# A change to a kernel

A Trainium2 kernel in Tile for eight cores. Each change is traced through the code before it is run; then its result is given, and at the end why.

## The inputs

From the reference program:

~~~python
D_MODEL = 1024
BATCH = 1
SEQ = 1024
DEPTH = 2
SB_HEADS = 8
SB_HEAD_DIM = 64
SB_WIDTH = SB_HEADS * SB_HEAD_DIM
RET_HEADS = 4
RET_HEAD_DIM = 128
RET_WIDTH = RET_HEADS * RET_HEAD_DIM
EVEN_IN = 3 * SB_WIDTH + 4 * RET_WIDTH
GLA_HEADS = 4
GLA_DK = 128
GLA_DV = 256
GLA_K_WIDTH = GLA_HEADS * GLA_DK
GLA_V_WIDTH = GLA_HEADS * GLA_DV
GLA_GATE_RANK = 16
GLA_GATE_TAU = 16.0
ODD_IN = 2 * GLA_K_WIDTH + 2 * GLA_V_WIDTH + GLA_GATE_RANK
D_FF = 2816
CONV_WIDTH = 3
Q_BLOCK = 128
RET_CHUNK = 128
GLA_CHUNK = 64
ROPE_BASE = 10000.0
EPS = 1e-6
N_EVEN = (DEPTH + 1) // 2
N_ODD = DEPTH // 2
kernel_name = "hybrid_stickbreak_retention_gla_convffn"
_drawn_inputs = setup_float32
def setup_float32(seed: int = 0) -> dict:
    key = jax.random.key(0)
    ks = jax.random.split(key, 20)
    f32 = jnp.float32
    def nrm(k, shape, scale):
        return jax.random.normal(k, shape, f32) * scale
    return {
        'x': nrm(ks[0], (BATCH, SEQ, D_MODEL), 1.0),
        'mix_norm_g': 1.0 + nrm(ks[1], (DEPTH, D_MODEL), 0.02),
        'even_w_in': nrm(ks[2], (N_EVEN, D_MODEL, EVEN_IN), D_MODEL ** -0.5),
        'sb_q_gain': 1.0 + nrm(ks[3], (N_EVEN, SB_HEAD_DIM), 0.02),
        'sb_k_gain': 1.0 + nrm(ks[4], (N_EVEN, SB_HEAD_DIM), 0.02),
        'ret_out_gain': 1.0 + nrm(ks[5], (N_EVEN, RET_HEAD_DIM), 0.02),
        'even_w_out': nrm(ks[6], (N_EVEN, SB_WIDTH + RET_WIDTH, D_MODEL), (SB_WIDTH + RET_WIDTH) ** -0.5),
        'odd_w_in': nrm(ks[7], (N_ODD, D_MODEL, ODD_IN), D_MODEL ** -0.5),
        'gla_w_alpha': nrm(ks[8], (N_ODD, GLA_GATE_RANK, GLA_K_WIDTH), GLA_GATE_RANK ** -0.5),
        'gla_b_alpha': nrm(ks[9], (N_ODD, GLA_K_WIDTH), 0.1),
        'gla_out_gain': 1.0 + nrm(ks[10], (N_ODD, GLA_DV), 0.02),
        'odd_w_out': nrm(ks[11], (N_ODD, GLA_V_WIDTH, D_MODEL), GLA_V_WIDTH ** -0.5),
        'ffn_norm_g': 1.0 + nrm(ks[12], (DEPTH, D_MODEL), 0.02),
        'ffn_w_up': nrm(ks[13], (DEPTH, D_MODEL, 2 * D_FF), D_MODEL ** -0.5),
        'ffn_conv_w': nrm(ks[14], (DEPTH, CONV_WIDTH, D_FF), CONV_WIDTH ** -0.5),
        'ffn_conv_b': nrm(ks[15], (DEPTH, D_FF), 0.01),
        'ffn_w_down': nrm(ks[16], (DEPTH, D_FF, D_MODEL), D_FF ** -0.5),
    }
def setup_float32(seed=0):
    import zlib
    import numpy as np
    out = dict(_drawn_inputs(seed))
    spreads = {}
    factors = {'sb_q_gain': 8.0,
     'sb_k_gain': 8.0,
     'ret_out_gain': 4.598,
     'gla_b_alpha': 2.909,
     'gla_out_gain': 6.198,
     'ffn_norm_g': 2.784,
     'ffn_conv_b': 7.837}
    for name, (base, spread) in spreads.items():
        noise = np.random.default_rng([zlib.crc32(name.encode()), seed]).standard_normal(out[name].shape)
        drawn = base * np.exp(spread * noise) if base else spread * noise
        out[name] = __import__('jax').numpy.asarray(drawn.astype(out[name].dtype))
    for name, factor in factors.items():
        out[name] = (out[name] * factor).astype(out[name].dtype)
    return out
def setup_inputs():
    return {k: jnp.asarray(v).astype(jnp.bfloat16) for k, v in setup_float32(0).items()}
~~~

## The kernel

This version passes the check below. Parts that the changes do not touch are left out, as marked.

~~~python
import numpy as np
import concourse.bass as bass
from concourse import mybir
from concourse.masks import make_identity
A = mybir.AluOpType
AF = mybir.ActivationFunctionType
BF = mybir.dt.bfloat16
F32 = mybir.dt.float32
G = [list(range(8))]
ALL = ("core_a", "core_b", "hbm")
def input_shard_spec():
    return {
# ... lines 13 to 19 left out
def _tables(nc):
# ... lines 21 to 25 left out
    cs = np.stack([lay(np.cos(ang)), lay(np.sin(ang))], axis=1).astype(np.float32)
# ... lines 27 to 34 left out
def kernel(tc, ins, outs):
    nc = tc.nc
    pid = nc.sync.partition_id()
    half = pid // 2
    odd = pid % 2
    cs_d, gam_d = _tables(nc)
    from contextlib import ExitStack
    with ExitStack() as es:
        cst = es.enter_context(tc.sbuf_pool(name="cst", bufs=1))
        wts = es.enter_context(tc.sbuf_pool(name="wts", bufs=1))
        act = es.enter_context(tc.sbuf_pool(name="act", bufs=2))
        hp = es.enter_context(tc.sbuf_pool(name="hp", bufs=4))
        ps = es.enter_context(tc.psum_pool(name="ps", bufs=2))
        def bank(tag, dt=F32):
# ... lines 49 to 55 stand in the diff
        cw = cst.tile([8, 352], BF, name="cw")
        mg = ins["mix_norm_g"]
        dma(out=vec0[:], in_=mg[0].rearrange("(k p) -> k p", p=128))
        xin = [hbuf().rearrange("p (t u) c -> p t (u c)", t=4) for _ in range(2)]
        xd = ins["x"][0].rearrange("(t p) c -> p t c", p=128)
        we = ins["even_w_in"][0].rearrange("(k p) c -> p k c", p=128)
        wqkv = wts.tile([128, 8, 192], BF, name="wqkv")
        for t in range(4):
# ... lines 64 to 71 stand in the diff
        dma(out=gB[:, 2], in_=ins["ret_out_gain"][0:1, bass.ds(odd * 64, 64)].to_broadcast([128, 64]))
        gam = cst.tile([128, 24], F32, name="gam")
        dma(out=gam[:], in_=gam_d[bass.ds(pid, 1), :, :].rearrange("o p c -> p (o c)"))
        w1 = wts.tile([128, 8, 448], BF, name="w1")
        dma(out=w1[:, :, 0:128], in_=we[:, :, bass.ds(half * 128 + 1536, 128)])
        dma(out=w1[:, :, 128:256], in_=we[:, :, bass.ds(half * 128 + 2048, 128)])
# ... lines 78 to 91 stand in the diff
        nc.vector.memset(lnscale[:], float(np.log(128.0**-0.5)))
        mneg = cst.tile([128, 128], BF, name="mneg")
        nc.gpsimd.memset(mneg[:], 0.0)
        nc.gpsimd.affine_select(
            out=mneg[:], in_=mneg[:], compare_op=A.is_gt, fill=-1e30, base=0, pattern=[[-1, 128]], channel_multiplier=1
        )
        zer = cst.tile([128, 1024], BF, name="zer")
        nc.gpsimd.memset(zer[:], 0.0)
        def rsqrt_pool(out, in_, scale):
            nc.gpsimd.tensor_scalar(out=out, in0=in_, scalar1=scale, scalar2=1e-6, op0=A.mult, op1=A.add)
            nc.gpsimd.tensor_tensor(out=out, in0=out, in1=mhalf[:, 0 : out.shape[1]], op=A.pow)
        def causal(ap):
            nc.gpsimd.affine_select(
                out=ap, in_=ap, compare_op=A.is_ge, fill=0.0, base=0, pattern=[[0, 4], [1, 128]], channel_multiplier=-1
            )
        g0T = cst.tile([128, 8], F32, name="g0T")
# ... lines 108 to 113 stand in the diff
        ss0 = cst.tile([128, 8], F32, name="ss0")
        rstd0 = cst.tile([128, 8], F32, name="rstd0")
        scv = cst.tile([128, 8], F32, name="scv")
        xT = [None, None]
        qT = sp.tile([128, 1024], BF, name="qT")
        kT = sp.tile([128, 1024], BF, name="kT")
        vsb = sp.tile([128, 8, 64], BF, name="vsb")
        ssq = cst.tile([128, 16], F32, name="ssq")
        rq_ = cst.tile([128, 16], F32, name="rq_")
        def prep(h):
            xT[h] = hbuf()
            for j in range(4):
                t = h * 4 + j
                junk = sp.tile([128, 1024], BF, name="junk")
                nc.scalar.activation(out=junk[:], in_=xin[h][:, j], func=AF.Square, accum_out=ss0[:, t : t + 1])
                pt = bank("T", BF)
                for k in range(8):
                    nc.tensor.transpose(pt[:, k * 128 : (k + 1) * 128], xin[h][:, j, k * 128 : (k + 1) * 128], ident[:])
                nc.vector.tensor_tensor(
                    out=xT[h][:, :, j * 128 : (j + 1) * 128],
                    in0=pt[:].rearrange("p (k q) -> p k q", k=8),
                    in1=g0T[:].unsqueeze(2).to_broadcast([128, 8, 128]),
                    op=A.mult,
                )
            sl = slice(h * 4, h * 4 + 4)
            rsqrt_pool(rstd0[:, sl], ss0[:, sl], 1.0 / 1024)
            nc.gpsimd.tensor_tensor(out=scv[:, sl], in0=rstd0[:, sl], in1=gam[:, 8 + h * 4 : 12 + h * 4], op=A.mult)
        def projB(h):
            qk = sp.tile([128, 4, 2, 64], F32, name="qk")
            for b in range(2):
                pb = bank("M")
# ... lines 145 to 155 left out
                pbv = pb[:, 0:384].rearrange("p (t d) -> p t d", t=2)
                nc.vector.tensor_tensor(
                    out=qk[:, b * 2 : b * 2 + 2].rearrange("p t a d -> p t (a d)"),
                    in0=pbv[:, :, 0:128],
                    in1=rstd0[:, t : t + 2].unsqueeze(2).to_broadcast([128, 2, 128]),
                    op=A.mult,
                )
                nc.vector.tensor_tensor(
                    out=vsb[:, t : t + 2],
                    in0=pbv[:, :, 128:192],
                    in1=rstd0[:, t : t + 2].unsqueeze(2).to_broadcast([128, 2, 64]),
# ... lines 167 to 173 stand in the diff
            rsqrt_pool(rq_[:, s8], ssq[:, s8], 1.0 / 64)
            qg = sp.tile([128, 4, 2, 64], F32, name="qg")
            nc.vector.tensor_tensor(
                out=qg[:], in0=qk[:], in1=gB[:, 0:2].unsqueeze(1).to_broadcast([128, 4, 2, 64]), op=A.mult
            )
            qgv = qg[:].rearrange("p t a d -> p (t a) d")
            nc.vector.tensor_tensor(
                out=qgv, in0=qgv, in1=rq_[:, s8].unsqueeze(2).to_broadcast([128, 8, 64]), op=A.mult
            )
            qc = sp.tile([128, 4, 4, 64], BF, name="qc")
            nc.vector.tensor_copy(out=qc[:, :, 0], in_=qg[:, :, 0])
            nc.gpsimd.tensor_copy(out=qc[:, :, 2], in_=qg[:, :, 1])
            nc.gpsimd.tensor_copy(out=qc[:, :, 3], in_=qg[:, :, 1])
            nc.vector.tensor_tensor(out=qc[:, :, 1], in0=qg[:, :, 0], in1=qc[:, :, 0], op=A.subtract)
            for a, dst in enumerate((qT, kT)):
                pt = bank("T", BF)
                for j in range(4):
                    nc.tensor.transpose(
                        pt[:, j * 128 : (j + 1) * 128],
                        qc[:, j, 2 * a : 2 * a + 2].rearrange("p a d -> p (a d)"),
                        ident[:],
                    )
                nc.vector.tensor_copy(out=dst[:, h * 512 : (h + 1) * 512], in_=pt[:, 0:512])
        rqkg = [None, None]
        rv = sp.tile([128, 8, 128], BF, name="rv")
        def projA(t):
            h, j = t // 4, t % 4
            if j == 0:
                rqkg[h] = wk.tile([128, 4, 320], BF, name="rqkg")
            pb = bank("M")
# ... lines 204 to 211 left out
            nc.scalar.activation(out=rqkg[h][:, j], in_=pb[:, 0:320], func=AF.Copy, scale=rstd0[:, t : t + 1])
            nc.scalar.activation(out=rv[:, t], in_=pb[:, 320:448], func=AF.Copy, scale=scv[:, t : t + 1])
        mixtok = act.tile([128, 8, 128], BF, name="mixtok")
        sbt = {}
        def sb1(i):
            W = (i + 1) * 128
            om = wk.tile([128, 1024], F32, name="om")
            bt = wk.tile([128, 1024], BF, name="bt")
            ex = wk.tile([128, 1026], BF, name="ex")
            for c in range(0, W, 512):
                n = min(512, W - c)
                last = c + n == W
                pz = bank("Z")
# ... lines 225 to 231 left out
                if last:
                    nc.tensor.matmul(pz[:, n - 128 : n], lhsT=ident[:], rhs=mneg[:], start=False, stop=True)
                nc.scalar.activation(out=om[:, c : c + n], in_=pz[:, 0:n], func=AF.Sigmoid, scale=-0.125)
                nc.scalar.activation(out=bt[:, c : c + n], in_=pz[:, 0:n], func=AF.Sigmoid, scale=0.125)
            nc.gpsimd.memset(ex[:, W + 1 : W + 2], 1.0)
            nc.vector.tensor_tensor_scan(
# ... lines 238 to 241 left out
                op0=A.mult,
                op1=A.add,
            )
            eng = nc.vector if i % 2 else nc.gpsimd
            eng.tensor_tensor(out=bt[:, 0:W], in0=bt[:, 0:W], in1=ex[:, 2 : W + 2], op=A.mult)
            sbt[i] = bt
        def sb2(i):
            W = (i + 1) * 128
            w = sbt[i]
            pt = bank("T", BF)
            for b in range(i + 1):
                nc.tensor.transpose(pt[:, b * 128 : (b + 1) * 128], w[:, b * 128 : (b + 1) * 128], ident[:])
            wT = wk.tile([128, 1024], BF, name="wT")
            nc.vector.tensor_copy(out=wT[:, 0:W], in_=pt[:, 0:W])
            po = bank("O")
# ... lines 257 to 261 left out
        cs = sp.tile([128, 2, 8, 64], F32, name="cs")
        rT = sp.tile([128, 2, 1024], BF, name="rT")
        stb = sp.tile([128, 8, 128], BF, name="stb")
        sso = cst.tile([128, 8], F32, name="sso")
        rso = cst.tile([128, 8], F32, name="rso")
        stp = [None]
        def ret(h):
            gs = slice(h * 4, h * 4 + 4)
            x = rqkg[h]
            sg = sp.tile([128, 4, 64], F32, name="sg")
            nc.scalar.activation(out=sg[:], in_=x[:, :, 256:320], func=AF.Sigmoid)
            nc.gpsimd.tensor_tensor(out=sg[:], in0=sg[:], in1=x[:, :, 256:320], op=A.mult)
            nc.gpsimd.tensor_tensor(
                out=sg[:], in0=sg[:], in1=gB[:, 2:3].to_broadcast([128, 4, 64]), op=A.mult
            )
            rro = sp.tile([128, 2, 4, 128], BF, name="rro")
# ... lines 278 to 285 stand in the diff
                eng.tensor_tensor(out=tb[:], in0=xa, in1=sb, op=A.mult)
                eng.tensor_tensor(out=rro[:, a, :, 0:64], in0=ta[:, :, 0], in1=tb[:, :, 1], op=A.subtract)
                eng.tensor_tensor(out=rro[:, a, :, 64:128], in0=ta[:, :, 1], in1=tb[:, :, 0], op=A.add)
                pt = bank("T", BF)
                for j in range(4):
                    nc.tensor.transpose(pt[:, j * 128 : (j + 1) * 128], rro[:, a, j], ident[:])
                nc.vector.tensor_copy(out=rT[:, a, h * 512 : (h + 1) * 512], in_=pt[:, 0:512])
            pc = bank("Z")
            ns = 4 if h == 0 else 3
            for j in range(ns):
                n = h * 4 + j
                nc.tensor.matmul(pc[:, j * 128 : (j + 1) * 128], lhsT=rro[:, 1, j], rhs=rv[:, n], start=True, stop=True)
            for j in range(ns):
                n = h * 4 + j
                st = wk.tile([128, 128], F32, name="st")
# ... lines 301 to 303 left out
                else:
                    nc.vector.tensor_tensor(out=st[:], in0=pj, in1=stp[0][:], op=A.add)
                nc.gpsimd.tensor_copy(out=stb[:, n + 1], in_=st[:])
                stp[0] = st
            pa = bank("Z")
# ... lines 309 to 312 left out
                )
            aT = sp.tile([128, 4, 128], BF, name="aT")
            nc.scalar.activation(out=aT[:].rearrange("p t q -> p (t q)"), in_=pa[:], func=AF.Copy)
            causal(aT[:])
            po = bank("O")
            for j in range(4):
                n = h * 4 + j
                js = slice(j * 128, (j + 1) * 128)
                nc.tensor.matmul(po[:, js], lhsT=aT[:, j], rhs=rv[:, n], start=True, stop=(n == 0))
                if n > 0:
# ... lines 323 to 331 stand in the diff
            for j in range(4):
                n = h * 4 + j
                nc.vector.scalar_tensor_tensor(
                    out=mixtok[:, n, 64:128],
                    in0=po[:, j * 128 : j * 128 + 64],
                    scalar=rso[:, n : n + 1],
                    in1=sg[:, j],
                    op0=A.mult,
                    op1=A.mult,
# ... lines 341 to 355 stand in the diff
            dma(out=cw[l * 4 + 3 : l * 4 + 4, :], in_=ins["ffn_conv_b"][l : l + 1, :])
        wo0 = wts.tile([128, 8, 128], BF, name="wo0")
        wov = ins["even_w_out"][0].rearrange("(s r p) c -> s p r c", s=2, p=64)
# ... lines 359 to 365 stand in the diff
                dma(out=wup[l][:, k : k + 4, 0:352], in_=wu[:, k : k + 4, bass.ds(pid * 352, 352)])
                dma(out=wup[l][:, k : k + 4, 352:704], in_=wu[:, k : k + 4, bass.ds(pid * 352 + 2816, 352)])
            wdn[l] = wts.tile([128, 3, 8, 128], BF, name=f"wdn{l}")
            wd = ins["ffn_w_down"][l].rearrange("(r q) c -> q r c", q=352)
# ... lines 370 to 376 stand in the diff
        dma(out=w3[:, :, 128:256], in_=wod[:, :, bass.ds(pid * 128 - odd * 256 + 1152, 128)])
        dma(out=w3[:, :, 256:384], in_=wod[:, :, bass.ds(pid * 128 + 2048, 128)])
        dma(out=w3[:, :, 384:400], in_=wod[:, :, 3072:3088])
        w4 = wts.tile([128, 8, 256], BF, name="w4")
        dma(out=w4[:, :, 0:128], in_=wod[:, :, bass.ds(half * 128, 128)])
        dma(out=w4[:, :, 128:256], in_=wod[:, :, bass.ds(half * 128 + 512, 128)])
        wal = wts.tile([16, 128], BF, name="wal")
# ... lines 384 to 390 stand in the diff
        def small_prep():
            pt = bank("T", BF)
            for t in range(8):
                nc.tensor.transpose(pt[:, t * 128 : (t + 1) * 128], xown[:, t], ident[:])
            nc.vector.tensor_copy(out=res[:], in_=pt[:])
            pv = bank("T", BF)
            nc.tensor.transpose(pv[:, 0:4], vec[:], ident[0:4, 0:4])
            nc.vector.tensor_copy(out=vT[:], in_=pv[:, 0:4])
            pt = bank("T", BF)
            for t in range(3):
                n = 128 if t < 2 else 96
                nc.tensor.transpose(pt[0:n, t * 8 : t * 8 + 8], cw[:, t * 128 : t * 128 + n], ident[0:8, 0:8])
            for t in range(3):
                n = 128 if t < 2 else 96
                nc.vector.tensor_copy(out=cT[0:n, t], in_=pt[0:n, t * 8 : t * 8 + 8])
# ... lines 406 to 493 stand in the diff
                            pu[0:n, :],
                            lhsT=wup[l][:, k, 352 + t * 128 : 352 + t * 128 + n],
                            rhs=hall[:, k],
                            start=(k == 0),
# ... lines 498 to 506 stand in the diff
                    n = 128 if t < 2 else 96
                    for r in range(8):
                        nc.tensor.matmul(
                            pd[:],
                            lhsT=wdn[l][0:n, t, r, :],
                            rhs=actall[0:n, t, r],
                            start=(t == 0 and r == 0),
                            stop=(t == 2 and r == 7),
                        )
# ... lines 516 to 521 stand in the diff
            sb1(i)
            projA(i)
            if i > 0:
                sb2(i - 1)
        sb2(3)
# ... lines 527 to 532 stand in the diff
            projA(i)
            if i > 4:
                sb2(i - 1)
# ... lines 536 to 579 stand in the diff
                    nc.tensor.matmul(
                        pb[:, 0:400],
                        lhsT=hall[:, k, t * 128 : (t + 1) * 128],
                        rhs=w3[:, k, :],
                        start=(k == 0),
# ... lines 585 to 599 stand in the diff
            nc.vector.tensor_scalar(out=mn[:], in0=pa[:], scalar1=vT[:, 3:4], scalar2=0.0, op0=A.add, op1=A.min)
            nc.vector.tensor_tensor_scan(
                out=gc[:, hs],
                data0=mn[:],
                data1=ew[:],
                initial=0.0 if h == 0 else gc[:, 511:512],
# ... lines 606 to 612 stand in the diff
                    nc.tensor.matmul(
                        pb[:], lhsT=w4[:, k, a * 128 : (a + 1) * 128], rhs=hall[:, k], start=(k == 0), stop=(k == 7)
                    )
                nc.vector.tensor_tensor(out=qkf[:, a], in0=pb[:], in1=rb[:], op=A.mult)
            lo, hi = (0, 3) if h == 0 else (3, 7)
            nc.vector.tensor_tensor(
                out=dd[:, lo:hi], in0=gcv[:, lo + 1 : hi + 1, 63], in1=gcv[:, lo:hi, 63], op=A.subtract
            )
            nc.scalar.activation(out=dd[:, lo:hi], in_=dd[:, lo:hi], func=AF.Exp, scale=1.0 / 16)
            dm = sp.tile([128, 4, 128], F32, name="dm")
            ep = sp.tile([128, 512], F32, name="ep")
            em = sp.tile([128, 512], F32, name="em")
            nc.vector.tensor_tensor(
                out=dm[:], in0=gcv[:, gs], in1=gcv[:, gs, 63:64].to_broadcast([128, 4, 128]), op=A.subtract
            )
            dmf = dm[:].rearrange("p n c -> p (n c)")
            nc.scalar.activation(out=ep[:], in_=dmf, func=AF.Exp, scale=1.0 / 16, bias=lnscale[:])
            nc.scalar.activation(out=em[:], in_=dmf, func=AF.Exp, scale=-1.0 / 16)
            rT2 = sp.tile([128, 2, 512], BF, name=f"rT2{h}")
            nc.vector.tensor_tensor(out=rT2[:, 1], in0=qkf[:, 1], in1=em[:], op=A.mult)
            nc.vector.tensor_tensor(out=rT2[:, 0], in0=qkf[:, 0], in1=ep[:], op=A.mult)
            ktok = sp.tile([128, 4, 128], BF, name="ktok")
            pt = bank("T", BF)
            for t in range(4):
# ... lines 637 to 643 stand in the diff
            pa = bank("Z")
            for j in range(4):
                cl = slice(j * 128, (j + 1) * 128)
                nc.tensor.matmul(pa[:, cl], lhsT=rT2[:, 1, cl], rhs=rT2[:, 0, cl], start=True, stop=True)
            aT = sp.tile([128, 4, 128], BF, name="aT1")
            nc.scalar.activation(out=aT[:].rearrange("p t q -> p (t q)"), in_=pa[:], func=AF.Copy)
            causal(aT[:])
            Sc = [None] * 4
            for j in range(4):
                n = h * 4 + j
                if n > 0:
                    Sc[j] = wk.tile([128, 256], BF, name="Sc", bufs=4)
                    nc.vector.tensor_scalar(
                        out=Sc[j][:], in0=Tp[0][:], scalar1=dd[:, n - 1 : n], scalar2=None, op0=A.mult
# ... lines 658 to 660 left out
                pc = bank("Z")
                nc.tensor.matmul(pc[:, 0:256], lhsT=ktok[:, j], rhs=vg[:, j, 0:256], start=True, stop=True)
                Tn = wk.tile([128, 256], F32, name="Tn")
                if n == 0:
                    nc.vector.tensor_copy(out=Tn[:], in_=pc[:, 0:256])
                else:
                    nc.vector.scalar_tensor_tensor(
                        out=Tn[:], in0=Tp[0][:], scalar=dd[:, n - 1 : n], in1=pc[:, 0:256], op0=A.mult, op1=A.add
                    )
                Tp[0] = Tn
            for j in range(0, 4, 2):
                po = bank("O")
                for jj in range(2):
                    n = h * 4 + j + jj
                    js = slice(jj * 256, (jj + 1) * 256)
                    nc.tensor.matmul(po[:, js], lhsT=aT[:, j + jj], rhs=vg[:, j + jj, 0:256], start=True, stop=(n == 0))
# ... lines 677 to 684 left out
                    sq = wk.tile([128, 256], BF, name="sq1")
                    nc.scalar.activation(out=sq[:], in_=po[:, js], func=AF.Square, accum_out=ss1[:, n : n + 1])
                n = h * 4 + j
                rsqrt_pool(rs1[:, n : n + 2], ss1[:, n : n + 2], 1.0 / 256)
                for jj in range(2):
                    nc.vector.scalar_tensor_tensor(
                        out=mixtok1[:, n + jj],
                        in0=po[:, jj * 256 : jj * 256 + 128],
                        scalar=rs1[:, n + jj : n + jj + 1],
                        in1=sr_[:, j + jj],
                        op0=A.mult,
                        op1=A.mult,
                    )
        hm = [None, None]
        for h in range(2):
            gla(h, *hn[h])
# ... lines 701 to 726 stand in the diff
~~~

## The check

Each version is built for the chip and then run in the instruction-level simulator with its race detector on. The run must end, and the outputs must be finite and agree with the reference within bounds. A version can fail by a data race, a semaphore race, a deadlock, NaN or inf, wrong values, a read of memory that it has not written, or a refusal by the build. The simulator fills memory that was never written with NaN and refuses most reads of bytes that still belong to an earlier tile. Tile gives a tile its slot at its first write; tiles of one tag take their slots in the order in which the code first writes them, while other ready work may be reordered; a deadlock over slots is found when the kernel is built. The race detector takes semaphore waits and drains, with what follows from them, as order. Queue order serves between TensorE's matmuls and transposes, except in the row-tile case below; on another engine it does not order a compute instruction's write after an earlier compute instruction's read, whatever the distance. It also counts as data races, when nothing orders them, two engines on one PSUM bank and 32-partition quadrant, reads included; two matmuls from different row tiles of one tiling mode into one bank and quadrant; and two Pool instructions in which different Q7 cores both read or both write the same 16 partitions, the cores being counted from each operand's start partition. A wait on an engine's compute instruction covers its earlier compute instructions. Most reads of SBUF or PSUM bytes last written under another tensor's name are refused, padding included.

## Change 1, to the kernel above

~~~diff
--- before.py
+++ after.py
@@ -49,7 +49,11 @@
             bufs = {"M": 3, "Z": 2, "T": 2, "O": 1}[tag]
             return ps.tile([128, 512] if dt == F32 else [128, 1024], dt, tag=tag, name="bk", bufs=bufs)
         def hbuf():
-            return hp.tile([128, 8, 512], BF, tag="hh", name="hh")
+            t = hp.tile([128, 4160], BF, tag="hh", name="hh")
+            return t[:, 0:4096].rearrange("p (r c) -> p r c", r=8)
+        def hbuf_ss():
+            t = hp.tile([128, 4160], BF, tag="hh", name="hh")
+            return t[:].rearrange("p (r c) -> p r c", r=8)
         dma = nc.sync.dma_start
         vec0 = cst.tile([8, 128], BF, name="vec0")
         vec = cst.tile([4, 128], BF, name="vec")
@@ -64,8 +68,6 @@
             dma(out=xin[0][:, t], in_=xd[:, t])
         for j in range(3):
             dma(out=wqkv[:, :, j * 64 : j * 64 + 64], in_=we[:, :, bass.ds(pid * 64 + j * 512, 64)])
-        for t in range(4):
-            dma(out=xin[1][:, t], in_=xd[:, t + 4])
         gB = cst.tile([128, 3, 64], BF, name="gB")
         dma(out=gB[:, 0], in_=ins["sb_q_gain"][0:1, :].to_broadcast([128, 64]))
         dma(out=gB[:, 1], in_=ins["sb_k_gain"][0:1, :].to_broadcast([128, 64]))
@@ -78,14 +80,12 @@
         dma(out=w1[:, :, 256:320], in_=we[:, :, bass.ds(pid * 64 + 3072, 64)])
         dma(out=w1[:, :, 320:384], in_=we[:, :, bass.ds(pid * 64 + 2560, 64)])
         dma(out=w1[:, :, 384:448], in_=we[:, :, bass.ds(pid * 64 - odd * 128 + 2624, 64)])
+        for t in range(4):
+            dma(out=xin[1][:, t], in_=xd[:, t + 4])
         ident = cst.tile([128, 128], BF, name="ident")
         make_identity(nc, ident[:])
         ones_c = cst.tile([128, 1], BF, name="ones_c")
         nc.vector.memset(ones_c[:], 1.0)
-        meanw = cst.tile([8, 128], F32, name="meanw")
-        nc.vector.memset(meanw[:], 1.0 / 1024)
-        eps = cst.tile([128, 1], F32, name="eps")
-        nc.vector.memset(eps[:], 1e-6)
         mhalf = cst.tile([128, 16], F32, name="mhalf")
         nc.vector.memset(mhalf[:], -0.5)
         lnscale = cst.tile([128, 1], F32, name="lnscale")
@@ -108,6 +108,8 @@
         pv = bank("T", BF)
         nc.tensor.transpose(pv[:, 0:8], vec0[:], ident[0:8, 0:8])
         nc.vector.tensor_copy(out=g0T[:], in_=pv[:, 0:8])
+        ffa = es.enter_context(tc.sbuf_pool(name="ffa", bufs=1))
+        fwk = es.enter_context(tc.sbuf_pool(name="fwk", bufs=2))
         scope = ExitStack()
         sp = scope.enter_context(tc.sbuf_pool(name="l0", bufs=1, reuse_waits="tile"))
         wk = scope.enter_context(tc.sbuf_pool(name="l0w", bufs=2, reuse_waits="tile"))
@@ -167,7 +169,7 @@
                     op=A.mult,
                 )
             qv = qk[:].rearrange("p t a d -> p (t a) d")
-            sq = sp.tile([128, 8, 64], F32, name="sqk")
+            sq = sp.tile([128, 8, 64], F32, name="sqo")
             nc.scalar.activation(out=sq[:], in_=qv, func=AF.Square)
             s8 = slice(h * 8, h * 8 + 8)
             nc.vector.tensor_reduce(out=ssq[:, s8], in_=sq[:], axis=mybir.AxisListType.X, op=A.add)
@@ -278,8 +280,8 @@
             for a in range(2):
                 eng = nc.vector if a == 0 else nc.gpsimd
                 xa = x[:, :, a * 128 : a * 128 + 128].rearrange("p t (u d) -> p t u d", u=2)
-                ta = sp.tile([128, 4, 2, 64], F32, name=f"ta{a}")
-                tb = sp.tile([128, 4, 2, 64], F32, name=f"tb{a}")
+                ta = sp.tile([128, 4, 2, 64], F32, name="ta")
+                tb = sp.tile([128, 4, 2, 64], F32, name="tb")
                 cb = cs[:, 0, gs].unsqueeze(2).to_broadcast([128, 4, 2, 64])
                 sb = cs[:, 1, gs].unsqueeze(2).to_broadcast([128, 4, 2, 64])
                 eng.tensor_tensor(out=ta[:], in0=xa, in1=cb, op=A.mult)
@@ -323,9 +325,10 @@
                     nc.tensor.matmul(
                         po[:, js], lhsT=rT[:, 0, n * 128 : (n + 1) * 128], rhs=stb[:, n], start=False, stop=True
                     )
-            sq = sp.tile([128, 4, 128], F32, name="sqo")
+            sq = sp.tile([128, 8, 64], F32, name="sqo")
             nc.scalar.activation(out=sq[:].rearrange("p t q -> p (t q)"), in_=po[:], func=AF.Square)
-            nc.vector.tensor_reduce(out=sso[:, gs], in_=sq[:], axis=mybir.AxisListType.X, op=A.add)
+            nc.vector.tensor_reduce(
+                out=sso[:, gs], in_=sq[:].rearrange("p (t a) q -> p t (a q)", a=2), axis=mybir.AxisListType.X, op=A.add)
             nc.gpsimd.tensor_tensor(out=sso[:, gs], in0=sso[:, gs], in1=gam[:, 16 + h * 4 : 20 + h * 4], op=A.mult)
             rsqrt_pool(rso[:, gs], sso[:, gs], 1.0)
             nc.gpsimd.tensor_tensor(out=rso[:, gs], in0=rso[:, gs], in1=gam[:, h * 4 : 4 + h * 4], op=A.mult)
@@ -341,15 +344,13 @@
                 )
         prep(0)
         projB(0)
-        prep(1)
-        projB(1)
         dma(out=cs[:], in_=cs_d[:])
         dma(out=vec[0:1, :], in_=mg[1:2, bass.ds(pid * 128, 128)])
         dma(out=vec[1:3, :], in_=ins["ffn_norm_g"][:, :])
         dma(out=vec[3:4, :], in_=ins["gla_b_alpha"][:, bass.ds(half * 128, 128)])
         gB1 = cst.tile([128, 128], BF, name="gB1")
         dma(out=gB1[:], in_=ins["gla_out_gain"][0:1, bass.ds(odd * 128, 128)].to_broadcast([128, 128]))
-        xown = sp.tile([128, 8, 128], BF, name="junk")
+        xown = sp.tile([128, 8, 128], BF, name="xown")
         dma(out=xown[:], in_=xd[:, :, bass.ds(pid * 128, 128)])
         for l in range(2):
             dma(out=cw[l * 4 : l * 4 + 3, :], in_=ins["ffn_conv_w"][l])
@@ -359,7 +360,7 @@
         dma(out=wo0[0:64], in_=wov[0])
         dma(out=wo0[64:128], in_=wov[1])
         wup, wdn = [None, None], [None, None]
-        def load_ffn(l):
+        def load_ffn(l, wts):
             wup[l] = wts.tile([128, 8, 704], BF, name=f"wup{l}")
             wu = ins["ffn_w_up"][l].rearrange("(k p) c -> p k c", p=128)
             for k in range(0, 8, 4):
@@ -370,7 +371,7 @@
             for t in range(3):
                 n = 128 if t < 2 else 96
                 dma(out=wdn[l][0:n, t], in_=wd[t * 128 : t * 128 + n])
-        load_ffn(0)
+        load_ffn(0, wts)
         wod = ins["odd_w_in"][0].rearrange("(k p) c -> p k c", p=128)
         w3 = wts.tile([128, 8, 400], BF, name="w3")
         dma(out=w3[:, :, 0:128], in_=wod[:, :, bass.ds(pid * 128 + 1024, 128)])
@@ -384,7 +385,6 @@
         dma(out=wal[:], in_=ins["gla_w_alpha"][0, :, bass.ds(half * 128, 128)])
         wo1 = wts.tile([128, 8, 128], BF, name="wo1")
         dma(out=wo1[:], in_=ins["odd_w_out"][0].rearrange("(r p) c -> p r c", p=128))
-        load_ffn(1)
         res = act.tile([128, 1024], BF, name="res", bufs=1)
         vT = cst.tile([128, 4], F32, name="vT")
         cT = cst.tile([128, 3, 8], F32, name="cT")
@@ -406,88 +406,105 @@
         def mix_gather(h, mixtok):
             dst = hbuf()
             mixT = act.tile([128, 512], BF, name="mixT")
-            with tc.collective(replica_groups=G, shared_outs=[dst[:]], sems=1) as cc:
+            with tc.collective(replica_groups=G, shared_outs=[dst], sems=1, stream=h) as cc:
                 pt = bank("T", BF)
                 for j in range(4):
                     nc.tensor.transpose(pt[:, j * 128 : (j + 1) * 128], mixtok[:, h * 4 + j], ident[:])
                 nc.vector.tensor_copy(out=mixT[:], in_=pt[:, 0:512])
-                inc = cc.remote_dma_broadcast_einops(dst[:], mixT[:], remote_sem=cc.sems[0], repeat="R p f -> S p R f")
-                cc.wait_inc(cc.sems[0], inc, acquire=[dst[:]])
+                inc = cc.remote_dma_broadcast_einops(dst, mixT[:], remote_sem=cc.sems[0], repeat="R p f -> S p R f")
+                cc.wait_inc(cc.sems[0], inc, acquire=[dst])
             return dst
         def post(h, mm, res, new, g):
             sl = slice(h * 512, (h + 1) * 512)
-            hg = act.tile([128, 512], BF, name="hg")
-            ssr = act.tile([1, 512], F32, name="ssr", bufs=1)
-            dst = hbuf()
-            ssd = act.tile([8, 512], F32, name="ssd")
-            with tc.collective(replica_groups=G, shared_outs=[dst[:], ssd[:]], sems=2) as cc:
+            hg = act.tile([128, 520], BF, name="hg")
+            dst = hbuf_ss()
+            with tc.collective(replica_groups=G, shared_outs=[dst], sems=1, stream=h) as cc:
                 pd = bank("M")
                 mm(pd)
                 nc.vector.tensor_tensor(out=new[:, sl], in0=pd[:], in1=res[:, sl], op=A.add)
-                nc.vector.tensor_scalar(out=hg[:], in0=new[:, sl], scalar1=g, scalar2=None, op0=A.mult)
-                inc = cc.remote_dma_broadcast_einops(dst[:], hg[:], remote_sem=cc.sems[0], repeat="R p f -> S p R f")
-                cc.wait_inc(cc.sems[0], inc, acquire=[dst[:]])
                 sq = act.tile([128, 512], BF, name="sqp", bufs=1)
                 nc.scalar.activation(out=sq[:], in_=new[:, sl], func=AF.Square)
+                nc.vector.tensor_scalar(out=hg[:, 0:512], in0=new[:, sl], scalar1=g, scalar2=None, op0=A.mult)
                 pss = bank("O")
-                nc.tensor.matmul(pss[0:1, :], lhsT=ones_c[:], rhs=sq[:], start=True, stop=True)
-                nc.scalar.activation(out=ssr[:], in_=pss[0:1, :], func=AF.Copy)
-                inc = cc.remote_dma_broadcast_einops(ssd[:], ssr[:], remote_sem=cc.sems[1], repeat="R p f -> S (R p) f")
-                cc.wait_inc(cc.sems[1], inc, acquire=[ssd[:]])
-            return dst, ssd
-        def rstd_bcast(ssd):
+                for t in range(4):
+                    nc.tensor.matmul(
+                        pss[:, t : t + 1], lhsT=sq[:, t * 128 : (t + 1) * 128], rhs=ones_c[:], start=True, stop=True
+                    )
+                nc.vector.tensor_copy(out=hg[:, 512:520].bitcast(F32), in_=pss[:, 0:4])
+                inc = cc.remote_dma_broadcast_einops(dst, hg[:], remote_sem=cc.sems[0], repeat="R p f -> S p R f")
+                cc.wait_inc(cc.sems[0], inc, acquire=[dst])
+            ssT = act.tile([128, 4], F32, name="ssT")
+            nc.vector.tensor_reduce(
+                out=ssT[:],
+                in_=dst[:, :, 512:520].bitcast(F32).rearrange("p r t -> p t r"),
+                axis=mybir.AxisListType.X,
+                op=A.add,
+            )
+            rsqrt_pool(ssT[:], ssT[:], 1.0 / 1024)
+            return dst[:, :, 0:512], ssT
+        def rstd_bcast(ssT):
+            hl = act.tile([128, 2, 4], BF, name="hl")
+            nc.vector.tensor_copy(out=hl[:, 0], in_=ssT[:])
+            nc.vector.tensor_tensor(out=hl[:, 1], in0=ssT[:], in1=hl[:, 0], op=A.subtract)
             rb = act.tile([128, 512], F32, name="rb")
             pr = bank("Z")
-            nc.tensor.matmul(pr[:], lhsT=meanw[:], rhs=ssd[:], start=True, stop=True)
-            nc.scalar.activation(out=rb[:], in_=pr[:], func=AF.Ln, bias=eps[:])
-            nc.scalar.activation(out=rb[:], in_=rb[:], func=AF.Exp, scale=-0.5)
+            for t in range(4):
+                for a in range(2):
+                    nc.tensor.matmul(
+                        pr[:, t * 128 : (t + 1) * 128],
+                        lhsT=hl[:, a, t : t + 1].to_broadcast([128, 128]),
+                        rhs=ident[:],
+                        start=(a == 0),
+                        stop=(a == 1),
+                    )
+            nc.scalar.activation(out=rb[:], in_=pr[:], func=AF.Copy)
             return rb
         def proj8(w, src):
             def mm(pd):
                 for r in range(8):
                     nc.tensor.matmul(pd[:], lhsT=w[:, r, :], rhs=src[:, r], start=(r == 0), stop=(r == 7))
             return mm
-        def ffn_up(l, h, hall, ssd, sp, wk, tails):
-            nc.scalar.preload_act_table_set("natural_log_exp_and_others")
-            rb = rstd_bcast(ssd)
-            actall = sp.tile([128, 3, 8, 512], BF, name=f"actall{h}")
-            for t in range(3):
-                n = 128 if t < 2 else 96
-                pu = bank("M")
-                for k in range(8):
-                    nc.tensor.matmul(
-                        pu[0:n, :],
-                        lhsT=wup[l][:, k, t * 128 : t * 128 + n],
-                        rhs=hall[:, k],
-                        start=(k == 0),
-                        stop=(k == 7),
-                    )
-                u = wk.tile([128, 514], BF, name="u")
-                if h == 0:
-                    nc.gpsimd.memset(u[:, 0:2], 0.0)
-                else:
-                    nc.gpsimd.tensor_copy(out=u[0:n, 0:2], in_=tails[t][0:n])
-                nc.vector.tensor_tensor(out=u[0:n, 2:514], in0=pu[0:n, :], in1=rb[0:n], op=A.mult)
-                if h == 0:
-                    tails[t] = cst.tile([128, 2], BF, name=f"tail{t}")
-                    nc.gpsimd.tensor_copy(out=tails[t][0:n], in_=u[0:n, 512:514])
-                uc = wk.tile([128, 512], F32, name="uc")
-                si = wk.tile([128, 512], F32, name="si")
-                av = wk.tile([128, 512], BF, name="av")
-                c = cT[0:n, t, l * 4 : l * 4 + 4]
-                nc.vector.tensor_scalar(
-                    out=uc[0:n], in0=u[0:n, 0:512], scalar1=c[:, 0:1], scalar2=c[:, 3:4], op0=A.mult, op1=A.add
-                )
-                nc.vector.scalar_tensor_tensor(
-                    out=uc[0:n], in0=u[0:n, 1:513], scalar=c[:, 1:2], in1=uc[0:n], op0=A.mult, op1=A.add
-                )
-                nc.vector.scalar_tensor_tensor(
-                    out=uc[0:n], in0=u[0:n, 2:514], scalar=c[:, 2:3], in1=uc[0:n], op0=A.mult, op1=A.add
-                )
-                nc.scalar.activation(out=si[0:n], in_=uc[0:n], func=AF.Silu)
-                nc.gpsimd.tensor_tensor(out=si[0:n], in0=si[0:n], in1=rb[0:n], op=A.mult)
-                dst = actall[0:n, t]
-                with tc.collective(replica_groups=G, shared_outs=[dst], sems=1) as cc:
+        def ffn_up(l, h, hall, ssT, actall, tails):
+            rb = rstd_bcast(ssT)
+            with tc.collective(
+                replica_groups=G, shared_outs=[actall[0 : 128 if t < 2 else 96, t] for t in range(3)], sems=3, stream=h
+            ) as cc:
+                for t in range(3):
+                    n = 128 if t < 2 else 96
+                    pu = bank("M")
+                    for k in range(8):
+                        nc.tensor.matmul(
+                            pu[0:n, :],
+                            lhsT=wup[l][:, k, t * 128 : t * 128 + n],
+                            rhs=hall[:, k],
+                            start=(k == 0),
+                            stop=(k == 7),
+                        )
+                    u = fwk.tile([128, 514], BF, name="u")
+                    if h == 0:
+                        nc.gpsimd.memset(u[:, 0:2], 0.0)
+                    else:
+                        nc.gpsimd.tensor_copy(out=u[0:n, 0:2], in_=tails[t][0:n])
+                    nc.vector.tensor_tensor(out=u[0:n, 2:514], in0=pu[0:n, :], in1=rb[0:n], op=A.mult)
+                    if h == 0:
+                        tails[t] = cst.tile([128, 2], BF, name=f"tail{t}_{l}")
+                        nc.gpsimd.tensor_copy(out=tails[t][0:n], in_=u[0:n, 512:514])
+                    uc = fwk.tile([128, 512], F32, name="uc")
+                    si = fwk.tile([128, 512], F32, name="si")
+                    av = fwk.tile([128, 512], BF, name="av")
+                    c = cT[0:n, t, l * 4 : l * 4 + 4]
+                    nc.vector.tensor_scalar(
+                        out=uc[0:n], in0=u[0:n, 0:512], scalar1=c[:, 0:1], scalar2=c[:, 3:4], op0=A.mult, op1=A.add
+                    )
+                    nc.vector.scalar_tensor_tensor(
+                        out=uc[0:n], in0=u[0:n, 1:513], scalar=c[:, 1:2], in1=uc[0:n], op0=A.mult, op1=A.add
+                    )
+                    nc.vector.scalar_tensor_tensor(
+                        out=uc[0:n], in0=u[0:n, 2:514], scalar=c[:, 2:3], in1=uc[0:n], op0=A.mult, op1=A.add
+                    )
+                    nc.scalar.activation(out=si[0:n], in_=uc[0:n], func=AF.Sigmoid)
+                    nc.gpsimd.tensor_tensor(out=uc[0:n], in0=uc[0:n], in1=rb[0:n], op=A.mult)
+                    nc.gpsimd.tensor_tensor(out=si[0:n], in0=si[0:n], in1=uc[0:n], op=A.mult)
                     pu = bank("M")
                     for k in range(8):
                         nc.tensor.matmul(
@@ -498,9 +515,9 @@
                             stop=(k == 7),
                         )
                     nc.vector.tensor_tensor(out=av[0:n], in0=pu[0:n, :], in1=si[0:n], op=A.mult)
-                    inc = cc.remote_dma_broadcast_einops(dst, av[0:n], remote_sem=cc.sems[0], repeat="R p f -> S p R f")
-                    cc.wait_inc(cc.sems[0], inc, acquire=[dst])
-            return actall
+                    dst = actall[0:n, t]
+                    inc = cc.remote_dma_broadcast_einops(dst, av[0:n], remote_sem=cc.sems[t], repeat="R p f -> S p R f")
+                    cc.wait_inc(cc.sems[t], inc, acquire=[dst])
         def down(l, actall):
             def mm(pd):
                 for t in range(3):
@@ -516,6 +533,10 @@
             return mm
         def hres():
             return act.tile([128, 1024], F32, name="hres")
+        def ff(l, h, pair):
+            ffn_up(l, h, pair[0], pair[1], actall[h], tails[l])
+        tails = [[None] * 3 for _ in range(2)]
+        actall = [ffa.tile([128, 3, 8, 512], BF, name="actall0"), None]
         h1 = hres()
         hn = [None, None]
         for i in range(4):
@@ -527,6 +548,8 @@
         ret(0)
         small_prep()
         mx = mix_gather(0, mixtok)
+        prep(1)
+        projB(1)
         hn[0] = post(0, proj8(wo0, mx), res, h1, vT[:, 1:2])
         for i in range(4, 8):
             sb1(i)
@@ -536,44 +559,41 @@
         ret(1)
         sb2(7)
         mx = mix_gather(1, mixtok)
+        ff(0, 0, hn[0])
         hn[1] = post(1, proj8(wo0, mx), res, h1, vT[:, 1:2])
         scope.close()
-        def ffn(l, hn, name):
-            scope = ExitStack()
-            sp = scope.enter_context(tc.sbuf_pool(name=name, bufs=1, reuse_waits="tile"))
-            wk = scope.enter_context(tc.sbuf_pool(name=name + "w", bufs=2, reuse_waits="tile"))
-            tails = [None] * 3
-            al = [ffn_up(l, h, hn[h][0], hn[h][1], sp, wk, tails) for h in range(2)]
-            return scope, al
-        scope, al = ffn(0, hn, "f0")
+        late = es.enter_context(tc.sbuf_pool(name="late", bufs=1, reuse_waits="tile"))
+        load_ffn(1, late)
+        l1e = es.enter_context(tc.sbuf_pool(name="l1e", bufs=1, reuse_waits="tile"))
+        gc = l1e.tile([128, 1024], F32, name="gc")
+        vg_ = [l1e.tile([128, 4, 400], BF, name=f"vg{h}") for h in range(2)]
+        gaT = l1e.tile([16, 512], BF, name="gaT")
+        ew = l1e.tile([128, 512], F32, name="ew")
+        mn = l1e.tile([128, 512], F32, name="mn")
+        scope = ExitStack()
+        sp = scope.enter_context(tc.sbuf_pool(name="f0", bufs=1, reuse_waits="tile"))
+        actall[1] = sp.tile([128, 3, 8, 512], BF, name="actall1")
+        ff(0, 1, hn[1])
         h2 = hres()
-        hn = [post(h, down(0, al[h]), h1, h2, vT[:, 0:1]) for h in range(2)]
+        hn = [post(h, down(0, actall[h]), h1, h2, vT[:, 0:1]) for h in range(2)]
         scope.close()
         scope = ExitStack()
         sp = scope.enter_context(tc.sbuf_pool(name="l1", bufs=1, reuse_waits="tile"))
         wk = scope.enter_context(tc.sbuf_pool(name="l1w", bufs=2, reuse_waits="tile"))
         mixtok1 = act.tile([128, 8, 128], BF, name="mixtok")
-        gc = sp.tile([128, 1024], F32, name="gc")
         gcv = gc[:].rearrange("p (n c) -> p n c", c=128)
         dd = cst.tile([128, 8], F32, name="dd")
         ss1 = cst.tile([128, 8], F32, name="ss1")
         rs1 = cst.tile([128, 8], F32, name="rs1")
         Tp = [None]
         h3 = hres()
-        def gla(h, hall, ssd):
+        def gla(h, hall, ssT):
             hs = slice(h * 512, (h + 1) * 512)
             gs = slice(h * 4, h * 4 + 4)
             nc.scalar.preload_act_table_set("natural_log_exp_and_others")
-            rT1 = wk.tile([128, 4], F32, name="rT1")
-            pr = bank("Z")
-            for t in range(4):
-                nc.tensor.matmul(
-                    pr[:, t : t + 1], lhsT=ssd[:, t * 128 : (t + 1) * 128], rhs=meanw[:, 0:1], start=True, stop=True
-                )
-            nc.scalar.activation(out=rT1[:], in_=pr[:, 0:4], func=AF.Ln, bias=eps[:])
-            nc.scalar.activation(out=rT1[:], in_=rT1[:], func=AF.Exp, scale=-0.5)
-            rb = rstd_bcast(ssd)
-            vg = sp.tile([128, 4, 400], BF, name=f"vg{h}")
+            rT1 = ssT
+            rb = rstd_bcast(ssT)
+            vg = vg_[h]
             for t in range(4):
                 pb = bank("M")
                 for k in range(8):
@@ -585,15 +605,12 @@
                         stop=(k == 7),
                     )
                 nc.scalar.activation(out=vg[:, t], in_=pb[:, 0:400], func=AF.Copy, scale=rT1[:, t : t + 1])
-            gaT = sp.tile([16, 512], BF, name="gaT")
             pt = bank("T", BF)
             for t in range(4):
                 nc.tensor.transpose(pt[0:16, t * 128 : (t + 1) * 128], vg[:, t, 384:400], ident[:])
             nc.vector.tensor_copy(out=gaT[:], in_=pt[0:16, 0:512])
             pa = bank("Z")
             nc.tensor.matmul(pa[:], lhsT=wal[:], rhs=gaT[:], start=True, stop=True)
-            ew = sp.tile([128, 512], F32, name="ew")
-            mn = sp.tile([128, 512], F32, name="mn")
             nc.scalar.activation(out=ew[:], in_=pa[:], func=AF.Abs, bias=vT[:, 3:4])
             nc.scalar.activation(out=ew[:], in_=ew[:], func=AF.Exp, scale=-1.0)
             nc.scalar.activation(out=ew[:], in_=ew[:], func=AF.Ln, bias=1.0)
@@ -606,7 +623,7 @@
                 op0=A.add,
                 op1=A.subtract,
             )
-            qkf = sp.tile([128, 2, 512], F32, name=f"qkf{h}")
+            qkf = sp.tile([128, 2, 512], F32, name="qkf")
             for a in range(2):
                 pb = bank("M")
                 for k in range(8):
@@ -637,7 +654,10 @@
                 nc.tensor.transpose(pt[:, t * 128 : (t + 1) * 128], rT2[:, 1, t * 128 : (t + 1) * 128], ident[:])
             nc.vector.tensor_copy(out=ktok[:].rearrange("p t d -> p (t d)"), in_=pt[:, 0:512])
             sr_ = sp.tile([128, 4, 128], F32, name="sr_")
-            nc.scalar.activation(out=sr_[:], in_=vg[:, :, 256:384], func=AF.Silu)
+            nc.scalar.activation(out=sr_[:], in_=vg[:, :, 256:384], func=AF.Exp, scale=-1.0)
+            nc.scalar.activation(out=sr_[:], in_=sr_[:], func=AF.Ln, bias=1.0)
+            nc.scalar.activation(out=sr_[:], in_=sr_[:], func=AF.Exp, scale=-1.0)
+            nc.gpsimd.tensor_tensor(out=sr_[:], in0=sr_[:], in1=vg[:, :, 256:384], op=A.mult)
             nc.gpsimd.tensor_tensor(
                 out=sr_[:], in0=sr_[:], in1=gB1[:].unsqueeze(1).to_broadcast([128, 4, 128]), op=A.mult
             )
@@ -701,26 +721,30 @@
             mx = mix_gather(h, mixtok1)
             hm[h] = post(h, proj8(wo1, mx), h2, h3, vT[:, 2:3])
         scope.close()
-        scope, al = ffn(1, hm, "f1")
+        scope = ExitStack()
+        sp = scope.enter_context(tc.sbuf_pool(name="f1", bufs=1, reuse_waits="tile"))
+        actall = [ffa.tile([128, 3, 8, 512], BF, name="actall0"), sp.tile([128, 3, 8, 512], BF, name="actall1")]
+        for h in range(2):
+            ff(1, h, hm[h])
         for h in range(2):
             sl = slice(h * 512, (h + 1) * 512)
             ob = act.tile([128, 512], BF, name="hg")
             ot = act.tile([128, 4, 128], BF, name="mixT")
-            oall = hp.tile([128, 4, 8, 128], BF, tag="hh", name="oall")
-            with tc.collective(replica_groups=G, shared_outs=[oall[:]], sems=1) as cc:
+            oall = hbuf().rearrange("p (t u) c -> p t (u c)", t=4).rearrange("p t (r c) -> p t r c", r=8)
+            with tc.collective(replica_groups=G, shared_outs=[oall], sems=1, stream=h) as cc:
                 pd = bank("M")
-                down(1, al[h])(pd)
+                down(1, actall[h])(pd)
                 nc.vector.tensor_tensor(out=ob[:], in0=pd[:], in1=h3[:, sl], op=A.add)
                 pt = bank("T", BF)
                 for j in range(4):
                     nc.tensor.transpose(pt[:, j * 128 : (j + 1) * 128], ob[:, j * 128 : (j + 1) * 128], ident[:])
                 nc.vector.tensor_copy(out=ot[:].rearrange("p t c -> p (t c)"), in_=pt[:, 0:512])
                 inc = cc.remote_dma_broadcast_einops(
-                    oall[:], ot[:], remote_sem=cc.sems[0], repeat="R p t c -> S p t R c"
-                )
-                cc.wait_inc(cc.sems[0], inc, acquire=[oall[:]])
+                    oall, ot[:], remote_sem=cc.sems[0], repeat="R p t c -> S p t R c"
+                )
+                cc.wait_inc(cc.sems[0], inc, acquire=[oall])
             nc.sync.dma_start(
                 out=outs[0][0].rearrange("(t p) c -> p t c", p=128)[:, h * 4 : h * 4 + 4],
-                in_=oall[:].rearrange("p t r c -> p t (r c)"),
+                in_=oall.rearrange("p t r c -> p t (r c)"),
             )
         scope.close()
~~~

### Trace

1. Inventory, in diff order.
 - `hbuf` becomes a 4160-column BF tile viewed as [128,8,512]. `hbuf_ss` views all of it as [128,8,520]. Both use tag "hh" with 4 slots.
 - The `xin[1]` loads move after `w1`. `meanw` and `eps` go.
 - Pools `ffa` (bufs 1) and `fwk` (bufs 2) open before l0.
 - `sqk` joins tag "sqo". `ta`/`tb` become one tag each. `xown` leaves tag "junk".
 - `prep(1)`/`projB(1)` move behind `mix_gather(0)`. `load_ffn(1, late)` moves behind l0's close.
 - `post` packs token sums into `hg[:, 512:520]` as fp32 and sends one broadcast on one semaphore. `rstd_bcast` uses `hl` and `ident`.
 - `ffn_up` becomes one collective with three semaphores. Silu becomes Sigmoid times its input.
 - `ff(0,0)` precedes `post(1)`. gla takes `vg_`, `gc`, `gaT`, `ew`, `mn` from `l1e`, and `sr_` uses Exp/Ln/Exp.
 - The output uses `hbuf()` and stream=h.

2. Tag "hh": can four slots deadlock? First writes run xin0, xin1, xT0, mx0, xT1, hn0, mx1, hn1. The fifth, xT1, needs xin0, whose readers are all in `prep(0)`. The sixth, hn0, needs xin1 (readers in `prep(1)`, earlier in code) or xT0 (last reader `projA(3)`, before `ret(0)`). mx1 takes the other. hn1 takes mx0's slot, whose readers ended in `post(0)`. In layer 1, hn0 and hn1 are held, then mx and hm0; the second mx takes the slot of hn0, which `gla(0)` has finished with. Every release depends only on earlier code, so no cycle forms.

3. Views. 8*520 = 4160, so `hbuf_ss` divides exactly, and the broadcast of [128,520] fills every byte of each rank's row. `hbuf` leaves columns 4096–4159 unwritten, but its view never reaches them. `xin` regroups 8x512 into 4x1024, and `oall` splits 1024 into 8x128. Both are contiguous, and `oall` matches `ot`. `dst[:, :, 0:512]` has row step 520, and each matmul takes one `hall[:, k]`, which is unit step.

4. The fp32 words. `hg[:, 512:520].bitcast(F32)` starts at byte 1024. In `dst` the word for rank r starts at r*1040+1024; both terms divide by 4, so the element alignment the Trainium skill's SBUF page asks for holds. The source `pss[:, 0:4]` is fp32 PSUM read by VectorE, and the output is in SBUF, so the PSUM narrow-write rule is not involved.

5. Is a random fp32 low half, seen as BF in the broadcast, a NaN on the way? About one half-word in 256 would have an all-ones exponent. Both ends of the copy are BF, so no cast happens and the bytes move unchanged; the next arithmetic reader is the fp32 `tensor_reduce`. Whether a finiteness check also looks at a DMA's typed bytes is not shown. This remains a risk, not an established fault.

6. Token sums. For t=0..3, `lhsT=sq[:, t*128:(t+1)*128]` with `rhs=ones_c` gives 128 token sums in column t. Each is a complete group in bank "O". Per the PSUM page, a later `first_mm` clears bits but not data, so columns 0–2 survive. After the reduce over r, eight ranks of 128 channels give 1024, matching `1.0 / 1024`; `mhalf[:, 0:4]` fits its 16 columns.

7. `rstd_bcast`: block t sums hi and lo. Output[p,q] = sum over k of hl[k]*ident[k,q] = hl[q], the value of token t*128+q on every partition. a=0 starts and a=1 accumulates before the next block starts, so clearing the bank's bits cannot disturb an open group. The stationary step 0 lies inside the quoted fast-load range. hi+lo keeps about 16 bits. `rT1 = ssT` has the same token layout as the vg rows.

8. ssT, two slots: layer 0 uses post(0), post(1). The next pair follows both `ff(0,*)`. hm0 needs hn0's ssT released, and `gla(0)` has already read it. `hl`, `rb` and `hg` turn over likewise.

9. Moved prep/projB. `ret(0)` with ns=4 touches `rv` 0–3 and `rT` 0–511, and `projA(0..3)` reads `scv` columns 0–3. `sb1(0..3)` reads at most 512 keys. None needs half 1. `projA(4)` and `sb1(4)` come after `projB(1)`. `xown` needed its own tag, since `prep(1)` writes `junk` after it; it has one.

10. Shared tags. `ta` a=1 (Pool) waits for a=0's VectorE readers, all earlier in code. "sqo" alternates projB(0), ret(0), projB(1), ret(1). The regroup `(t a) q -> t (a q)` with a=2 restores [128,4,128].

11. ffn_up. For t=2, n=96, and the shared out is `actall[0:96, 2]`; `down` reads only 0:96. Semaphores 0,1,2 each serve one broadcast and one wait, so no wait can be met by another's increment. `av` has two slots; the third waits for the first send. Sigmoid(uc), then `uc*rb`, then the product equals silu(uc)*rb. `tail{t}_{l}` is written in h=0 before h=1 reads. The second `actall0` waits for layer 0's `down`. All Pool operands are SBUF.

12. sr_: Exp(-x), Ln(1+.), Exp(-.) is the sigmoid, then times x; projected inputs of this scale do not overflow fp32.

13. Space at its peak (l0 open), from printed tiles: wts 42496, hp 33280, act about 23800, cst about 5100, ffa 24576, fwk about 12300, l0 37888, l0w about 26600. The sum is near 206000 of about 212,800 bytes, leaving over 6 KiB; some tiles may sit in omitted lines. After l0 closes: late 17408 + l1e 15616 + actall1 24576 = 57600, below l0's 64500. Pools close last-in first-out.

14. Removed names: the printed users of `meanw`, `eps` and `ssd` are all rewritten. Separate streams for h=0 and h=1 depend on builder behaviour not shown; all cores run the same order, and each `cc.wait_inc` acquires the read region before its readers.

15. Weighing: no step reached a certain fault. The riskiest new access is the fp32 sum inside the BF broadcast, closed by `dst[:, :, 512:520].bitcast(F32)` after `cc.wait_inc(cc.sems[0], inc, acquire=[dst])`. Remaining doubts are a finiteness check on that copy, space, and stream ordering. The forecast is a pass.

Verdict before the run: it passes the check (chance of passing: 68 in 100).

### Result

The version produced NaN or inf.

~~~text
concourse.bass_interp.WorkerFailure: Worker process crashed during simulation: 6 (exit code 1)
Worker 6 raised bass_rust.NonfiniteError: hg_698 has 4 nan elements, 0.006009615384615385%
~~~

## Trying a fix

Step 5 names this fault: 4 of `hg_698`'s 128 × 520 elements, the printed 0.006009615384615385%, are NaN as bf16, being low halves of sums stored through `hg[:, 512:520].bitcast(F32)`. The repair must send genuine bf16 numbers: a rounded part and its remainder, in the same eight columns.

~~~diff
--- before.py
+++ after.py
@@ -431,14 +431,17 @@
                         pss[:, t : t + 1], lhsT=sq[:, t * 128 : (t + 1) * 128], rhs=ones_c[:], start=True, stop=True
                     )
-                nc.vector.tensor_copy(out=hg[:, 512:520].bitcast(F32), in_=pss[:, 0:4])
+                nc.vector.tensor_copy(out=hg[:, 512:516], in_=pss[:, 0:4])
+                nc.vector.tensor_tensor(out=hg[:, 516:520], in0=pss[:, 0:4], in1=hg[:, 512:516], op=A.subtract)
                 inc = cc.remote_dma_broadcast_einops(dst, hg[:], remote_sem=cc.sems[0], repeat="R p f -> S p R f")
                 cc.wait_inc(cc.sems[0], inc, acquire=[dst])
-            ssT = act.tile([128, 4], F32, name="ssT")
+            ss8 = act.tile([128, 8], F32, name="ss8")
             nc.vector.tensor_reduce(
-                out=ssT[:],
-                in_=dst[:, :, 512:520].bitcast(F32).rearrange("p r t -> p t r"),
+                out=ss8[:],
+                in_=dst[:, :, 512:520].rearrange("p r t -> p t r"),
                 axis=mybir.AxisListType.X,
                 op=A.add,
             )
+            ssT = act.tile([128, 4], F32, name="ssT")
+            nc.vector.tensor_tensor(out=ssT[:], in0=ss8[:, 0:4], in1=ss8[:, 4:8], op=A.add)
             rsqrt_pool(ssT[:], ssT[:], 1.0 / 1024)
             return dst[:, :, 0:512], ssT
~~~

Every element of `hg` is now a finite bf16 value, and rounded part plus remainder keeps about 16 bits of each sum. The fp32 reduce and the add restore the total over eight ranks. The subtract has one PSUM input, and `ss8` costs only a few dozen bytes. The remaining risk is a second fault behind the first: the streams, or a race in the moved code, neither of which this run reached for certain. Chance of passing: 74 in 100.

The patched version passed the check.

The run confirms that `hg` may carry eight genuine bf16 values per partition in place of four fp32 words; it tests the sender's split and the receiver's add together, so neither is proven alone, and the patched version was not run on a chip. The patch cures the fault: no raw half is stored, and the single broadcast and its order stay. It gives up the fp32 sum for about 16 bits. The "must" above is too strong: sums sent in an F32 tile of their own, as before the change, store no raw half in a bf16 tile either, at the price of a second broadcast.

## Why change 1 failed

The deciding rule fits the message: elements are judged by the dtype in which an instruction reads them, here bf16. Of the 65536 bf16 patterns 254 are NaN, so the 512 low halves of near-uniform bits in one tile give about two. The broadcast of `hg[:]` is the likely place of the check. Before the change the sums travelled in `ssr`, an F32 tile, and were finite there.

On a chip the broadcast moves bytes between BF ends and the only arithmetic reader takes them back as F32, so only the checker objects (not run).

The trace in hindsight. Step 5 found the place and came close: it counted one half-word in 256 with an all-ones exponent, then left it as "a risk, not an established fault". It did not multiply. With about two NaNs expected per send, and six calls of `post` on each core, 48 tiles over eight cores are exposed. A run with none was out of reach once `hg[:]` is judged as bf16. The printed check lists "NaN or inf" among its failures, beside the line that the outputs must be finite.

Step 15 then named `dst[:, :, 512:520].bitcast(F32)` after the wait as the closing line. That line guards the receiver's read; the objection falls on the sender's `hg`, which is BF. Its "no step reached a certain fault" is therefore wrong in effect. Step 12's overflow claim was asserted without a number, though the patched version passed with those lines. Step 9 overstates that `xown` needed its own tag: its readers in `small_prep()` come before `prep(1)` in the code, so a shared `junk` slot would only have made `prep(1)` wait. The byte sums in step 13 for `wts`, `late` and `l1e` recount correctly, and the patched version built and passed with the space, slots and streams that steps 2, 13 and 14 weighed.

To carry over. When a change packs fp32 words into a bf16 tile through `bitcast`, count the low halves that form bf16 NaN or inf patterns and check whether any later instruction, a broadcast included, reads the tile as bf16. Under this simulator such a half, once covered by a bf16 read like this broadcast, fails even if the tile's final reader uses F32.
